# A change to a kernel

A Trainium2 kernel in Tile. Each change is traced through the code before it is run; then its result is given, and at the end why.

## The inputs

From the reference program:

~~~python
D_MODEL = 1024
BATCH = 1
SEQ = 512
DEPTH = 1
MEM_LEN = 256
HEAD_DIM = 64
CONV_CH = D_MODEL // 4
ATTN_HEADS = (3 * D_MODEL // 4) // HEAD_DIM
ATTN_WIDTH = ATTN_HEADS * HEAD_DIM
MIX_WIDTH = CONV_CH + ATTN_WIDTH
IN_WIDTH = 2 * CONV_CH + 3 * ATTN_WIDTH
CONV_KERNEL = 31
DILATED_BRANCHES = ((128, 1), (512, 4), (2048, 16))
ROPE_THETA = 10000.0
MEM_HEADS = 4
MEM_HEAD_DIM = D_MODEL // MEM_HEADS
N_GROUPS = 4
EXPERTS_PER_GROUP = 8
N_EXPERTS = N_GROUPS * EXPERTS_PER_GROUP
TOP_K = 2
EXPERT_FF = D_MODEL // 2
DISPATCH_BLOCK = 256
NORM_EPS = 1e-6
LN_EPS = 1e-5
kernel_name = 'hybrid_conv_dilated_attn_hmoe_encoder'
_drawn_inputs = setup_inputs
def setup_inputs(seed: int = 0) -> dict:
    key = jax.random.key(seed)
    ks = jax.random.split(key, 26)
    f32 = jnp.float32
    D = D_MODEL
    def nrm(k, shape, scale):
        return jax.random.normal(k, shape, f32) * scale
    def gain(k, shape):
        return 1.0 + 0.02 * jax.random.normal(k, shape, f32)
    return {
        'x': jax.random.normal(ks[0], (BATCH, SEQ, D), f32),
        'mem': jax.random.normal(ks[1], (BATCH, MEM_LEN, D), f32),
        'positions': jnp.arange(SEQ, dtype=jnp.int32),
        'mix_norm_g': gain(ks[2], (DEPTH, D)),
        'w_in': nrm(ks[3], (DEPTH, D, IN_WIDTH), D ** -0.5),
        'conv_dw_w': nrm(ks[4], (DEPTH, CONV_KERNEL, CONV_CH), CONV_KERNEL ** -0.5),
        'conv_dw_b': nrm(ks[5], (DEPTH, CONV_CH), 0.02),
        'conv_ln_g': gain(ks[6], (DEPTH, CONV_CH)),
        'conv_ln_b': nrm(ks[7], (DEPTH, CONV_CH), 0.02),
        'conv_out_g': gain(ks[8], (DEPTH, CONV_CH)),
        'attn_out_g': gain(ks[9], (DEPTH, ATTN_WIDTH)),
        'w_out': nrm(ks[10], (DEPTH, MIX_WIDTH, D), MIX_WIDTH ** -0.5),
        'xattn_norm_g': gain(ks[11], (DEPTH, D)),
        'mem_norm_g': gain(ks[12], (DEPTH, D)),
        'w_xq': nrm(ks[13], (DEPTH, D, D), D ** -0.5),
        'w_xk': nrm(ks[14], (DEPTH, D, D), D ** -0.5),
        'w_xv': nrm(ks[15], (DEPTH, D, D), D ** -0.5),
        'w_xo': nrm(ks[16], (DEPTH, D, D), D ** -0.5),
        'moe_norm_g': gain(ks[17], (DEPTH, D)),
        'w_group': nrm(ks[18], (DEPTH, D, N_GROUPS), D ** -0.5),
        'b_group': nrm(ks[19], (DEPTH, N_GROUPS), 0.01),
        'w_router': nrm(ks[20], (DEPTH, D, N_EXPERTS), D ** -0.5),
        'b_router': nrm(ks[21], (DEPTH, N_EXPERTS), 0.01),
        'w1': nrm(ks[22], (DEPTH, N_EXPERTS, D, EXPERT_FF), D ** -0.5),
        'w3': nrm(ks[23], (DEPTH, N_EXPERTS, D, EXPERT_FF), D ** -0.5),
        'w2': nrm(ks[24], (DEPTH, N_EXPERTS, EXPERT_FF, D), EXPERT_FF ** -0.5),
        'final_norm_g': gain(ks[25], (D,)),
    }
def setup_inputs(seed=0):
    import zlib
    import numpy as np
    out = dict(_drawn_inputs(seed))
    spreads = {}
    factors = {'conv_ln_g': 3.106,
     'conv_ln_b': 4.205,
     'conv_out_g': 3.412,
     'attn_out_g': 2.676,
     'xattn_norm_g': 8.0,
     'mem_norm_g': 7.333,
     'b_group': 28.408,
     'b_router': 46.112,
     'final_norm_g': 7.909,
     'moe_norm_g': 8.0}
    for name, (base, spread) in spreads.items():
        noise = np.random.default_rng([zlib.crc32(name.encode()), seed]).standard_normal(out[name].shape)
        drawn = base * np.exp(spread * noise) if base else spread * noise
        out[name] = __import__('jax').numpy.asarray(drawn.astype(out[name].dtype))
    for name, factor in factors.items():
        out[name] = (out[name] * factor).astype(out[name].dtype)
    return out
~~~

## The kernel

This version passes the check below. Parts that the changes do not touch are left out, as marked.

~~~python
from contextlib import ExitStack, contextmanager, nullcontext
import numpy as np
import concourse.bass as bass
import concourse.tile as tile
from concourse import mybir
F32 = mybir.dt.float32
F32R = mybir.dt.float32r
I32 = mybir.dt.int32
BF = mybir.dt.bfloat16
AF = mybir.ActivationFunctionType
ALU = mybir.AluOpType
AX = mybir.AxisListType
PSUM = bass.MemoryType.PSUM
S = 512
D = 1024
NT = S // 128
DC = D // 128
# ... lines 18 to 23 left out
NE = 32
NG = 4
FF = 512
CAP = 64
# ... lines 28 to 30 left out
V_XA, V_MEM, V_MOE, V_DW, V_DB, V_LG, V_LB, V_CO, V_AO, V_FN, V_MIX, V_N = 0, 8, 16, 24, 86, 88, 90, 92, 94, 100, 108, 116
# ... lines 32 to 48 left out
    for _ in range(5):
# ... lines 50 to 54 left out
def rows(ap, n):
    return bass.AP(tensor=ap.tensor, offset=ap.offset, ap=[[0, 128], [1, n]])
def rows2(ap):
    return bass.AP(tensor=ap.tensor, offset=ap.offset, ap=[[2, 128], [256, 4], [1, 2]])
def swapped(c):
    return c & 4 | (c & 1) << 1 | c >> 1 & 1
class K:
# ... lines 62 to 67 left out
        if self.dbg is not None and name in self.dbg:
            self.nc.sync.dma_start(self.dbg[name], ap)
    def ps(self, tag, shape=(128, 512), dt=F32):
        return self.psum.tile(list(shape), dt, tag=tag, name=f"ps_{tag}", bufs=self.PSB[tag])
    def copy(self, out, in_):
        self.flip ^= 1
        if self.flip:
            self.nc.scalar.activation(out, in_, AF.Copy)
        else:
            self.nc.vector.tensor_copy(out, in_)
# ... lines 78 to 93 left out
    def queued(self):
# ... lines 95 to 97 left out
        last = {}
        E = mybir.EngineType
        for i in traced[n:]:
            if i.engine in (E.PE, E.Activation, E.DVE, E.Pool) and not isinstance(i, mybir.InstDMACopy):
                if i.engine in last:
                    self.tc.add_manual_dep(i, last[i.engine].name, mybir.DependencyInfo(
                        mybir.DependencyClass.NoSync, mybir.DependencyReason.DATA), reason="queued")
                last[i.engine] = i
    def mm(self, *args, **kw):
        ins = self.nc.tensor.matmul(*args, **kw)
        return self.tc.keep_in_program_order(ins) if self.ordered else ins
# ... lines 109 to 111 left out
    def mm3(self, out, lhs, rhs, first, last):
        mm = self.mm
        (lh, ll), (rh, rl) = lhs, rhs
        mm(out, lh, rh, start=first, stop=False)
        mm(out, lh, rl, start=False, stop=False)
        mm(out, ll, rh, start=False, stop=last)
# ... lines 118 to 128 left out
            hi = pool.tile([128, 4, 256], F32R, name="whi", tag="whi")
            lo = pool.tile([128, 4, 256], F32R, name="wlo", tag="wlo")
# ... lines 131 to 151 left out
    def setup(self, ctx):
        nc, tc, a = self.nc, self.tc, self.a
        self.PSB = {"pj": 2, "tr": 2, "s": 2, "o": 1, "m": 1}
        self.psum = ctx.enter_context(tc.tile_pool(name="psum", bufs=1, space=PSUM))
        cp = self.cp = ctx.enter_context(tc.tile_pool(name="consts", bufs=1))
# ... lines 157 to 162 left out
        self.inv, self.ident, self.slot = early[:, 0:32], early[:, 32:160], early[:, C_SLOT - C_INV:C_W - C_INV]
        self.ones = cp.tile([128, 128], F32, name="ones")
        self.mhalf = cp.tile([128, 8], F32, name="mhalf")
        self.VT = cp.tile([128, V_N], F32, name="vt")
# ... lines 167 to 215 left out
    def begin(self):
# ... lines 217 to 232 left out
        self.hT = (hi, lo)
# ... lines 234 to 239 left out
        def turned(ps, t):
            for c in (0, 4, 1, 5, 2, 6, 3, 7):
                i = (c // 4) * 2 + t % 2
                nc.tensor.transpose(ps[c % 4][:, i * 128:i * 128 + 128], xs[:, t, c * 128:c * 128 + 128], self.ident)
        def part(ps, g, c):
            p = ps[c % 4][:, (c // 4) * 256:(c // 4) * 256 + 256]
            sl = slice(g * 256, g * 256 + 256)
            self.split(p, hi[:, c, sl], lo[:, c, sl], scale=self.VT[:, V_MIX + c:V_MIX + c + 1])
        def products(g, out, k, which):
            for i in range(2):
                (lh, ll), (rh, rl) = self.tok(self.hT, k, 2 * g + i), w(k)
# ... lines 251 to 255 left out
        with self.queued():
            p = self.ps("pj")
            for i in range(WARM):
                nc.tensor.matmul(p, warm, warm[:].unsqueeze(1).to_broadcast([128, 4, 128]), start=True, stop=True)
            ps = [self.ps(tag) for tag in ("tr", "s", "tr", "s")]
            out = [self.ps("pj") for _ in range(2)]
# ... lines 262 to 274 left out
            ps = [self.ps(tag) for tag in ("o", "m", "tr", "s")]
            out += [self.ps(tag) for tag in ("tr", "s")]
# ... lines 277 to 304 left out
    def tok(self, T, k, t):
        sl = slice(t * 128, t * 128 + 128)
        hi, lo = T
        return hi[:, k, sl], (lo[k // 4][:, k % 4, sl] if isinstance(lo, list) else lo[:, k, sl])
    def conv_products(self):
# ... lines 310 to 316 left out
        for t in range(NT):
            dg = self.at.tile([128, 128], F32, name="dg", tag="ru")
            nc.vector.tensor_scalar(dg, self.ident, self.rs0[:, t:t + 1], 0.5, op0=ALU.mult, op1=ALU.mult)
            nc.tensor.matmul(p[:, t * 128:t * 128 + 128], self.ones, dg, start=True, stop=True)
# ... lines 321 to 323 left out
        for m in range(2):
            p = self.ps("pj")
            for k in range(DC):
                self.mm3(p, wg(k, m * 128, m * 128 + 128), (self.hT[0][:, k, :], self.hT[1][:, k, :]), k == 0, k == DC - 1)
# ... lines 328 to 331 left out
        for m in range(2):
            p = self.ps("pj")
            for k in range(DC):
                self.mm3(p, wa(k, m * 128, m * 128 + 128), (self.hT[0][:, k, :], self.hT[1][:, k, :]), k == 0, k == DC - 1)
            nc.vector.tensor_tensor(self.cpad[:, m, 15:15 + S], p, sg[:, m, :], op=ALU.mult)
    def conv_depthwise(self):
        nc = self.nc
        self.cacc = self.cv.tile([128, 2, S], F32, name="sg")
        w = lambda k, m: self.VT[:, V_DW + 2 * k + m:V_DW + 2 * k + m + 1]
        b = lambda m: self.VT[:, V_DB + m:V_DB + m + 1]
# ... lines 342 to 361 left out
    def conv_finish(self):
# ... lines 363 to 365 left out
        for t in range(NT):
            p = self.ps("m")
            for m in range(2):
                nc.tensor.transpose(p[:, m * 128:m * 128 + 128], self.cacc[:, m, t * 128:t * 128 + 128], self.ident)
# ... lines 370 to 378 left out
        for m in range(2):
            p = self.ps("m")
            for t in range(NT):
                nc.tensor.transpose(p[:, t * 128:t * 128 + 128], z[t][:, m * 128:m * 128 + 128], self.ident)
            nc.vector.tensor_scalar(zz2[:, m, :], p, self.VT[:, V_LG + m:V_LG + m + 1], self.VT[:, V_LB + m:V_LB + m + 1],
                                    op0=ALU.mult, op1=ALU.add)
        for m in range(2):
# ... lines 386 to 388 left out
            self.split(zz2[:, m, :], hi[:, m, :], lo[:, m, :], scale=self.VT[:, V_CO + m:V_CO + m + 1])
# ... lines 390 to 400 left out
    def project_pair(self, j):
        w = self.pair_weights(j)
        out = []
        for t in range(NT):
            p = self.ps("pj")
            for k in range(DC):
                self.mm3(p[:, 0:256], self.tok(self.hT, k, t), w(k), k == 0, k == DC - 1)
            out.append(self.rotated(p, t))
        return out
    def rotated(self, p, t):
# ... lines 411 to 414 left out
        cos = self.cs[:, t, :].unsqueeze(1).to_broadcast([128, 8, 32])
        sin = self.sn[:, t, :].unsqueeze(1).to_broadcast([128, 8, 32])
# ... lines 417 to 423 left out
    def project_v(self, g, w=None):
        w = w or self.v_weights(g)
        out = []
        for t in range(NT):
            p = self.ps("pj")
            for k in range(DC):
                self.mm3(p[:, 0:256], self.tok(self.hT, k, t), w(k), k == 0, k == DC - 1)
            v = self.at.tile([128, 256], F32, name="v", bufs=8)
            self.nc.scalar.activation(v, p[:, 0:256], AF.Copy, scale=self.rs0[:, t:t + 1])
            out.append(v)
        return out
    def pair_operands(self, qr):
        nc = self.nc
        own = (slice(0, 64), slice(64, 128))
# ... lines 438 to 440 left out
        for src, hi in ((0, qs), (2, ks)):
            p = self.ps("tr")
            for t in range(NT):
                nc.tensor.transpose(p[:, t * 128:t * 128 + 128], qr[t][:, src:src + 2, :].rearrange("p x f -> p (x f)"),
                                    self.ident)
            for i in range(2):
                a, b = own[i], own[1 - i]
                nc.scalar.activation(hi[i][a, :], p[a, :], AF.Copy)
                if src == 0:
                    nc.vector.tensor_tensor(hi[i][b, :], p[a, :], hi[i][a, :].bitcast(F32), op=ALU.subtract)
                else:
                    nc.scalar.activation(hi[i][b, :], p[a, :], AF.Copy)
                    nc.vector.tensor_tensor(kl[i][a, :], p[a, :], hi[i][a, :].bitcast(F32), op=ALU.subtract)
        return [(qs[i], ks[i], kl[i]) for i in range(2)]
    def low_keys(self):
# ... lines 456 to 458 left out
        for i in range(2):
            b = slice(64 - 64 * i, 128 - 64 * i)
# ... lines 461 to 483 left out
    def head_transposed(self, ws):
        pt = []
        for t in range(NT):
            p2 = self.ps("tr")
            for kt in range(NT):
                self.nc.tensor.transpose(p2[:, kt * 128:kt * 128 + 128], ws[t][:, kt * 128:kt * 128 + 128], self.ident)
            if t % 2 == 0:
                pt.append(self.at.tile([128, NT, 256], F32, name="pt", bufs=4))
            self.copy(pt[-1][:, :, (t % 2) * 128:(t % 2) * 128 + 128], p2.rearrange("p (a b) -> p a b", a=NT))
        return pt
    def attend_out(self, j, pts, v):
# ... lines 495 to 503 left out
        self.split(o, self.aT[0][:, 2 + j, :], self.aT[1][:, 2 + j, :], scale=self.VT[:, V_AO + j:V_AO + j + 1])
# ... lines 505 to 513 left out
    def column_sums(self, src, name):
        p = self.ps("m")
        for t in range(NT):
            self.nc.tensor.matmul(p[:, t:t + 1], src[:, t * 128:t * 128 + 128], self.ones[:, 0:1], start=True, stop=True)
# ... lines 518 to 520 left out
    def mem_transposed(self):
        nc = self.nc
        m = [self.wst.tile([128, D], F32, name="mem", tag="wst") for _ in range(2)]
# ... lines 524 to 530 left out
        self.rsqrt(rs, ss, 1.0 / D, 1e-6)
        for t in range(2):
            nc.scalar.activation(m[t], m[t], AF.Copy, scale=rs[:, t:t + 1])
        for c in range(DC):
            p = self.ps("m")
            for t in range(2):
                nc.tensor.transpose(p[:, t * 128:t * 128 + 128], m[t][:, c * 128:c * 128 + 128], self.ident)
            self.split(p[:, 0:ML], T[:, 0, c, :], T[:, 1, c, :], scale=self.VT[:, V_MEM + c:V_MEM + c + 1])
        self.memT = T
    def mem_keys(self):
        T = self.memT
        self.KT = self.act.tile([128, 2, DC, ML], F32R, name="KmT", tag="act")
        for u in range(4):
            w = self.wunit([(self.a["w_xk"][0], u * 256, 256)])
            for m in range(2):
                p = self.ps("pj")
# ... lines 547 to 549 left out
    def mem_values(self, u):
        T = self.memT
        if u == 0:
            self.Vm = self.act.tile([128, 2, 2, D], F32R, name="Vm", tag="act")
        w = self.wunit([(self.a["w_xv"][0], u * 256, 256)])
        for t in range(2):
            p = self.ps("pj")
# ... lines 557 to 560 left out
    def mix_unit(self, u, w, t, at={}):
        nc = self.nc
        p = self.ps(("pj", "s")[t % 2])
# ... lines 564 to 569 left out
    def cross_unit(self, u, w, t, at={}):
        p = self.ps(("pj", "s")[t % 2])
# ... lines 572 to 577 left out
    def residual(self, name, unit, tiles, pool, before=None):
# ... lines 579 to 587 left out
        tiles(lambda u, t, at={}: unit(u, w[u - 2], t, at), drop)
    def half_transposed(self, t, b, tag, between=None):
        p = self.ps(tag)
        for c in range(4):
            if c == 2 and between:
                between()
# ... lines 594 to 599 left out
    def mix_out(self, pool):
# ... lines 601 to 603 left out
        lo = [self.xk.tile([128, 4, S], F32R, name="h2T_lo", tag="x8", bufs=4) for _ in range(2)]
        ss = self.sf.tile([128, NT, 2], F32, name="ss2", bufs=1)
        def half_done(t, b):
            p = self.half_transposed(t, b, "tr")
            sl = slice(t * 128, t * 128 + 128)
            self.split(p, hi[:, b * 4:b * 4 + 4, sl], lo[b][:, :, sl])
# ... lines 610 to 623 left out
        self.rsqrt(self.rs2, self.rs2, 1.0 / D, 1e-6)
# ... lines 625 to 628 left out
    def cross_queries(self, h):
# ... lines 630 to 633 left out
        ps = [self.ps(tag) for tag in (("o", "m") if h == 0 else ("pj", "pj"))]
        n = 2 if h == 0 else 1
        for i in range(n):
            sl = slice(i * S // n, (i + 1) * S // n)
            for m in range(2):
                for k in range(DC):
                    self.mm3(ps[m][:, sl], w(k, m * 128, m * 128 + 128),
                             (self.h2T[0][:, k, sl], self.h2T[1][k // 4][:, k % 4, sl]), k == 0, k == DC - 1)
# ... lines 642 to 644 left out
    def cross_softmax(self, h):
        nc = self.nc
        pw = []
        for t in range(NT):
            p = self.ps("s")
            for c in range(2):
                cc = 2 * h + c
                q, sl = self.qT[h // 2], slice(t * 128, t * 128 + 128)
                qq = (q[:, 0, cc % 4, sl], q[:, 1, cc % 4, sl])
# ... lines 654 to 666 left out
    def cross_turned(self, pw):
        nc = self.nc
        pts = []
        for kt in range(2):
            p = self.ps("tr")
            for t in range(NT):
                nc.tensor.transpose(p[:, t * 128:t * 128 + 128], pw[t][:, kt * 128:kt * 128 + 128], self.ident)
# ... lines 674 to 678 left out
    def cross_values(self, h, pts):
        if h == 0:
            self.oT = [self.xk.tile([128, 2, DC, 128], F32R, name="oT", tag="x8", bufs=4) for _ in range(NT)]
# ... lines 682 to 690 left out
    def cross_out(self, loads):
# ... lines 692 to 696 left out
        self.G = self.xm.tile([128, NT, NE], F32, name="G")
        self.M = self.xm.tile([128, NT, NE], BF, name="M")
        self.RK = self.xm.tile([128, NT, NE], F32, name="RK")
        lgs = self.rt.tile([128, NT, 36], F32, name="lg", bufs=1)
        hTs, logits, ranks = {}, {}, {}
        def turned(t, b, between=None):
            p = self.half_transposed(t, b, "tr", between)
            hTs[t, b] = hT = self.rh.tile([128, 4, 128], F32, name="hmT")
            copied = nc.scalar.activation(hT, p, AF.Copy)
            with self.behind(copied):
                self.half_squares(self.rw, t, b, ss)
        def routed(t, b):
            hT = hTs.pop((t, b))
            if b == 0:
                logits[t] = self.ps(("m", "o")[t % 2])
            for k in range(4):
                self.mm(logits[t][:, 0:36], hT[:, k, :], self.wr[:, b * 4 + k, :], start=b == 0 and k == 0,
                        stop=b == 1 and k == 3)
            if b == 1:
                self.oT[t] = None
                self.hm.append(self.xk.tile([128, 2, D], F32R, name="hm", tag="x8", bufs=4))
                ranks[t] = self.route_tile(t, logits.pop(t), ss, rs, lgs)
        def tiles(unit, drop):
            do = lambda f, *args: (lambda: f(*args))
            rank = lambda t: ranks[t]()
            with self.in_order():
# ... lines 723 to 736 left out
                add, self.gathered = self.first_gather()
# ... lines 738 to 750 left out
    def route_tile(self, t, p, ss, rs, lgs):
# ... lines 752 to 757 left out
        self.rsqrt(r, r, 1.0 / D, 1e-6)
        lg = lgs[:, t, :]
        V.scalar_tensor_tensor(lg, p[:, 0:36], r, self.br, op0=ALU.mult, op1=ALU.add)
        rev = self.C[:, C_REV - C_LT:C_REV - C_LT + NE]
        gl, el = lg[:, 0:NG], lg[:, NG:NG + NE]
        def keys(v, m, n, name):
            k, key = one(name + "k"), row(name + "key", n)
            V.scalar_tensor_tensor(key, v, m, rev[:, 0:n], op0=ALU.is_equal, op1=ALU.mult)
# ... lines 766 to 774 left out
        em = row("em", NE)
        by_group = lambda v: v.rearrange("p (g e) -> p g e", g=NG)
        masked(by_group(em), by_group(el), pen[:].unsqueeze(2).to_broadcast([128, NG, NE // NG]), m1)
        key1, k1 = keys(em, m1, NE, "a")
        no1 = row("no1", NE)
        V.tensor_scalar(no1, key1, k1, -2.0 * BIG, op0=ALU.is_equal, op1=ALU.mult)
        masked(em, em, no1, m2)
        key2, k2 = keys(em, m2, NE, "b")
        oh2 = row("oh2", NE)
        V.tensor_scalar(oh2, key2, k2, None, op0=ALU.is_equal)
        M = self.M[:, t, :]
        V.scalar_tensor_tensor(M, no1, 0.0, oh2, op0=ALU.is_lt, op1=ALU.add)
        with self.tc.high_priority(offset=-60 if t < NT - 1 else 0):
            h = self.xacc[:, t, :]
            for b in range(2):
                c = slice(b * 512, b * 512 + 512)
# ... lines 791 to 795 left out
                else:
                    hn = self.rh.tile([128, 512], F32, name="hn", tag="hmT")
                    nc.scalar.activation(parts(hn[:]), turned, AF.Copy, scale=r)
# ... lines 799 to 813 left out
        def rank():
            p = self.ps(("m", "o")[t % 2])
            for t0 in range(t):
                self.mm(p[:, 0:NE], self.onesb, self.M[:, t0, :], start=t0 == 0, stop=False)
            self.mm(p[:, 0:NE], self.LTb, M, start=t == 0, stop=True)
            V.scalar_tensor_tensor(self.RK[:, t, :], p[:, 0:NE], 1.0, M, op0=ALU.add, op1=ALU.mult)
        return rank
    def counts(self):
        nc = self.nc
        p = self.ps("o")
        for t in range(NT):
            nc.tensor.matmul(p[:, 0:NE], self.onesb, self.M[:, t, :], start=t == 0, stop=t == NT - 1)
        cm = self.xm.tile([128, 1], F32, name="cm")
        nc.vector.tensor_reduce(cm, p[:, 0:NE], AX.X, ALU.max)
# ... lines 828 to 831 left out
    def load(self, count=1):
        for _ in range(count):
            n = self.loaded
            while n in FIRST:
                n += 1
            if n >= len(PIECES):
                return
            self.loaded = n + 1
            left = len(PIECES) - n
            if left > 4:
                self.fetch(n, self.region(n))
            elif left == 1:
                for j in range(2):
                    for k in range(4):
                        c0 = 512 + j * 256
                        w = self.a["w2"][0, NE - 2:NE, k * 128:k * 128 + 128, c0:c0 + 256]
                        self.nc.sync.dma_start(self.last_piece(j, k), w.rearrange("e p f -> p e f"))
    def fetch(self, n, to):
        pr, kind, k, e = PIECES[n]
        if e is None:
            w = self.a["w2"][0, 2 * pr:2 * pr + 2, k * 128:k * 128 + 128, 0:512].rearrange("e p f -> p e f")
            self.nc.sync.dma_start(to, w)
            return
        w = self.a[("w1", "w3", "w2")[kind]][0, 2 * pr + e]
        if kind < 2:
# ... lines 857 to 860 left out
    def load_first(self, i):
        n = FIRST[i]
        self.first[n] = to = self.wsp.tile([128, 2, 512], F32, name="first", tag=("whi", "wlo")[i > 1])
        self.fetch(n, to[:])
    def region(self, n):
        return self.ring[(n - sum(f < n for f in FIRST)) % len(self.ring)]
    def piece(self, *which):
        n = PIECES.index(which)
        return self.first.pop(n)[:] if n in FIRST else self.region(n)
    def last_piece(self, j, k):
        r = self.region(len(PIECES) - 4 + 2 * j + k // 2)
        return r[:, k % 2, :].rearrange("p (e f) -> p e f", e=2)
    def hot(self, oh, d, t):
        self.nc.vector.tensor_tensor(oh[:, t, :].rearrange("p (e s) -> p e s", s=CAP),
                                     self.iota[:].unsqueeze(1).to_broadcast([128, 4, CAP]),
                                     self.RK[:, t, 4 * d:4 * d + 4].unsqueeze(2).to_broadcast([128, 4, CAP]), op=ALU.is_equal)
    def take(self, p, oh, cc, t, start, stop):
        for i in range(2):
            self.mm(p[:, cc % 2 * 256:cc % 2 * 256 + 256], self.hm[t][:, i, cc * 128:cc * 128 + 128], oh[:, t, :],
                    start=start and i == 0, stop=stop and i == 1)
    def put(self, xT, p, cc):
        g = self.gmo[:, swapped(cc):swapped(cc) + 1]
        src = p[:, cc % 2 * 256:cc % 2 * 256 + 256]
        if cc // 2 % 2:
            self.nc.scalar.activation(xT[cc // 4][:, cc % 4, :], src, AF.Copy, scale=g)
        else:
            self.nc.vector.tensor_scalar(xT[cc // 4][:, cc % 4, :], src, g, None, op0=ALU.mult)
    def slots(self):
        return (self.mr.tile([128, NT, 4 * CAP], F32R, name="onehot", bufs=1),
                lambda: [self.wsp.tile([128, 4, 4 * CAP], F32, name="xT", tag="whi") for _ in range(2)])
    def first_gather(self):
        oh, xT = self.slots()
        ps = [self.ps(tag) for tag in ("tr", "s", "s", "tr")]
        def add(t, chunks=range(DC)):
            if chunks[0] == 0:
                self.hot(oh, 0, t)
            for cc in chunks:
                self.take(ps[cc // 2], oh, cc, t, t == 0 and cc % 2 == 0, t == NT - 1 and cc % 2 == 1)
        def end():
            x = xT()
            put = lambda chunks: [self.put(x, ps[cc // 2], cc) for cc in chunks]
            def rest():
                add(NT - 1, range(DC // 2, DC))
                put(range(DC // 2, DC))
# ... lines 905 to 912 stand in the diff
                    self.take(p, oh, cc, t, t == 0, t == NT - 1)
            for cc in (2 * b, 2 * b + 1):
                self.put(xT, p, cc)
    def by_expert(self):
        nc = self.nc
        p = self.ps("m")
        for t in range(NT):
            self.turn(p[0:NE, t * 128:t * 128 + 128], self.RK[:, t, :])
        self.RT = self.mx.tile([128, S], BF, name="rkT")
        nc.gpsimd.memset(self.RT, 0.0)
        nc.vector.tensor_copy(self.RT[0:NE, :], p[0:NE, :])
        self.idb = self.mx.tile([128, NE], BF, name="idb")
        nc.vector.tensor_copy(self.idb, self.ident[:, 0:NE])
        self.Ghl = self.mx.tile([128, NT, NE // 4, 2, 4], F32R, name="ghl")
        for t in range(NT):
            G = self.G[:, t, :].rearrange("p (d e) -> p d e", e=4)
            self.split(G, self.Ghl[:, t, :, 0, :], self.Ghl[:, t, :, 1, :])
    def slot_gates(self, d, oh):
        gt = self.sm.tile([128, 2], F32, name="gt", bufs=2)
        for j in range(2):
            p = self.ps(("o", "m")[j])
            for t in range(NT):
                self.mm(p[:, 0:8], oh[:, t, j * 128:j * 128 + 128], self.Ghl[:, t, d].rearrange("p i e -> p (i e)"),
                        start=t == 0, stop=t == NT - 1)
            for i in range(2):
                q, e = slice(i * 64, i * 64 + 64), 2 * j + i
# ... lines 939 to 988 stand in the diff
                for i in range(2):
                    self.mm(ps[h][i * 64:i * 64 + 64, :], hT[:, k, i * 64:i * 64 + 64], w[i][:, h, :],
                            start=k == 0, stop=k == 3)
            self.load(2)
        out = []
        for h in range(2):
            ys = self.wsp.tile([128, 2, 512], F32R, name="ys", tag="wlo")
            self.gated(ys, ps[h], gt, 512)
            out.append(ys)
        return out
    def gated(self, ys, p, gt, n, before=None):
        nc = self.nc
        nc.scalar.activation(ys[:, 0, 0:n], p[:, 0:n], AF.Copy, scale=gt)
        if before:
            before()
        nc.vector.scalar_tensor_tensor(ys[:, 1, 0:n], p[:, 0:n], gt, ys[:, 0, 0:n].bitcast(F32), op0=ALU.mult,
                                       op1=ALU.subtract)
    def outputs(self, w, hT, gt, n, ys, before=None):
        p = self.ps("s")
        for k in range(4):
            for i in range(2):
                self.mm(p[i * 64:i * 64 + 64, 0:n], hT[:, k, i * 64:i * 64 + 64], w(i, k),
# ... lines 1011 to 1016 stand in the diff
            then(t)
    def scatter_tile(self, t, parts, c0, n, tags):
        ops = [(ct, ys[:, i, 0:n]) for ct, ys in parts for i in range(2)]
        p = self.ps(tags[t % len(tags)])
        for j, (ct, y) in enumerate(ops):
# ... lines 1022 to 1065 stand in the diff
            w = ((lambda e, k: self.piece(pr, 2, k, None)[:, e, :]) if j == 0 else
                 (lambda e, k: self.last_piece(j - 1, k)[:, e, :]))
            ys = self.outputs(w, hT, gt, c1 - c0, y2[j % 2], before)
            return [(ct, ys)], c0, c1 - c0, ("o", "m", "tr", "tr")
        steps = {0: [(0, 0)], 1: [(1, 0)], 2: [(0, 1), (2, 0), (1, 1)],
# ... lines 1071 to 1076 stand in the diff
        with self.queued():
            last = out(2, lambda: self.scatter_tile(0, *todo))
            for t in range(1, NT):
                self.scatter_tile(t, *todo)
            self.finish_part(0, 0, 512, [NT - 1])
            self.finish_part(1, 512, 768, range(NT))
# ... lines 1083 to 1100 stand in the diff
        nc = self.nc
        for t in tiles:
            x = self.xacc[:, t, c0:c1]
            nc.scalar.activation(self.fj[:, 0:c1 - c0], x, AF.Square, scale=1.0 / 32.0,
                                 accum_out=self.fss[:, t, j:j + 1])
            if j == 0:
                nc.gpsimd.tensor_tensor(self.fo[t][:, 0:512], x, self.fg[:, 0:512], op=ALU.mult)
    def finish_step(self, step, t):
        nc = self.nc
        x, r, s2 = self.xacc[:, t, 768:D], self.frs[:, t:t + 1], self.fss[:, t, 2:3]
        if step == 0:
            nc.vector.tensor_tensor_reduce(self.fk[:, 0:256], x, x, 1.0 / D, 1e-6, ALU.mult, ALU.add, s2)
        elif step == 1:
            nc.vector.tensor_scalar(r, s2, self.fss[:, t, 0:1], self.fss[:, t, 1:2], op0=ALU.add, op1=ALU.add)
            nc.gpsimd.tensor_tensor(r, r, self.mhalf[:, 0:1], op=ALU.pow)
        else:
            fo = self.fo[t]
            nc.scalar.activation(fo[:, 0:512], fo[:, 0:512], AF.Copy, scale=r)
            nc.vector.scalar_tensor_tensor(fo[:, 512:D], self.xacc[:, t, 512:D], r, self.fg[:, 512:D],
                                           op0=ALU.mult, op1=ALU.mult)
            nc.sync.dma_start(self.a["out"][0, t * 128:t * 128 + 128, :], fo)
    def overflow(self, pool):
        nc, tc, a = self.nc, self.tc, self.a
        go = pool.tile([128, NT, NE], F32, name="go")
        hT = self.act.tile([128, DC, S], F32, name="ohT", tag="act")
        for t in range(NT):
            nc.vector.scalar_tensor_tensor(go[:, t, :], self.RK[:, t, :], CAP + 0.5, self.G[:, t, :],
                                           op0=ALU.is_ge, op1=ALU.mult)
            h = pool.tile([128, D], F32, name="oh")
            nc.vector.tensor_tensor(h, self.hm[t][:, 0, :].bitcast(F32), self.hm[t][:, 1, :].bitcast(F32), op=ALU.add)
            for b in range(2):
                p = self.ps("tr")
                for c in range(4):
                    cc = b * 4 + c
                    nc.tensor.transpose(p[:, c * 128:c * 128 + 128], h[:, cc * 128:cc * 128 + 128], self.ident)
                for c in range(4):
                    cc = swapped(b * 4 + c)
                    nc.vector.tensor_scalar(hT[:, cc, t * 128:t * 128 + 128], p[:, c * 128:c * 128 + 128],
                                            self.gmo[:, cc:cc + 1], None, op0=ALU.mult)
        with tc.For_i(0, NE, 1) as e:
            w1 = self.act.tile([128, DC, FF], F32, name="ow1", tag="act")
            w3 = self.act.tile([128, DC, FF], F32, name="ow3", tag="act")
            w2 = pool.tile([128, FF // 128, D], F32, name="ow2")
# ... lines 1144 to 1152 left out
            for f in range(FF // 128):
                ps = []
                for w, tag in ((w1, "pj"), (w3, "s")):
                    p = self.ps(tag)
                    for k in range(DC):
                        nc.tensor.matmul(p, w[:, k, f * 128:f * 128 + 128], hT[:, k, :], start=k == 0, stop=k == DC - 1)
                    ps.append(p)
                nc.scalar.activation(sT[:, f, :], ps[0], AF.Silu)
                nc.vector.tensor_tensor(sT[:, f, :], sT[:, f, :], ps[1], op=ALU.mult)
            for t in range(NT):
                for nh in range(2):
                    p = self.ps("pj")
# ... lines 1165 to 1169 left out
    def finish(self, pool):
        nc = self.nc
        fg = pool.tile([128, D], F32, name="ofg")
        nc.sync.dma_start(fg, rows(self.a["final_norm_g"], D))
        for t in range(NT):
            o = pool.tile([128, D], F32, name="fo", bufs=1)
            ss = self.sm.tile([128, 1], F32, name="nss", bufs=2)
            rs = self.sm.tile([128, 1], F32, name="nrs", bufs=2)
            nc.scalar.activation(o, self.xacc[:, t, :], AF.Square, accum_out=ss)
            self.rsqrt(rs, ss, 1.0 / D, 1e-6)
            nc.vector.scalar_tensor_tensor(o, self.xacc[:, t, :], rs, fg, op0=ALU.mult, op1=ALU.mult)
            nc.sync.dma_start(self.a["out"][0, t * 128:t * 128 + 128, :], o)
    def run(self, ctx):
        nc, tc, a = self.nc, self.tc, self.a
        self.sm = ctx.enter_context(tc.tile_pool(name="small", bufs=2))
# ... lines 1185 to 1187 left out
        self.wsp = sctx.enter_context(tc.tile_pool(name="wsp", bufs=4))
# ... lines 1189 to 1191 left out
        with tc.tile_pool(name="conv", bufs=1, side="right") as self.cv, \
                tc.tile_pool(name="att", bufs=2, side="right") as self.at:
# ... lines 1194 to 1196 left out
            nc.gpsimd.memset(self.ones, 1.0)
# ... lines 1198 to 1242 left out
        self.xacc = xm.tile([128, NT, D], F32, name="xacc")
        with tc.tile_pool(name="w2", bufs=2, side="right") as w2:
            self.mix_out(w2)
        self.qT = {}
        with tc.tile_pool(name="xp", bufs=2, side="right") as self.xp:
# ... lines 1248 to 1263 left out
        region = lambda pool, n, tag=None: pool.tile([128, n, 2, 512], F32, name="ring", tag=tag or "ring")
# ... lines 1265 to 1268 left out
        self.rh = rctx.enter_context(tc.tile_pool(name="rows", bufs=2, side="right"))
# ... lines 1270 to 1273 left out
        nc.sync.dma_start(self.wr[:, :, NG:NG + NE], a["w_router"][0].rearrange("(k p) e -> p k e", p=128))
        nc.sync.dma_start(self.br[:, 0:NG], rows(a["b_group"], NG))
        nc.sync.dma_start(self.br[:, NG:NG + NE], rows(a["b_router"], NE))
        nc.gpsimd.tensor_tensor(self.wr, self.wr, self.VT[:, V_MOE:V_MOE + 8].unsqueeze(2).to_broadcast([128, DC, 36]),
                                op=ALU.mult)
        self.C = rt.tile([128, C_INV - C_LT], F32, name="cst", bufs=1)
        nc.sync.dma_start(self.C, a["const"][:, C_LT:C_INV])
        self.iota = xm.tile([128, CAP], F32, name="iota")
        nc.sync.dma_start(self.iota, a["const"][:, C_IOTA:C_IOTA + CAP])
        self.onesb = xm.tile([128, 128], BF, name="onesb")
        nc.gpsimd.memset(self.onesb, 1.0)
        self.LTb = rt.tile([128, 128], BF, name="ltb", bufs=1)
        nc.gpsimd.tensor_copy(self.LTb, self.C[:, 0:128])
        self.ring, self.loaded, self.first, self.halves = [], 0, {}, {}
        for pool, n, tag in ((r1, RING1, None),) + ((self.act, 4, "act"),) * 5:
            self.add_regions(region(pool, n, tag))
        for i in range(len(self.ring)):
            self.load()
        def loads(i):
            if i == 0:
                for _ in range(3):
                    self.add_regions(region(self.wst, 1, "wst"))
                    self.load()
            else:
                for k in ((0, 1, 2, 3), (4, 5))[i - 1]:
                    self.load_first(k)
        self.cross_out(loads)
        rctx.close()
        wctx.close()
        self.mx = mctx.enter_context(tc.tile_pool(name="mx", bufs=1))
        for i in range(RING2):
# ... lines 1305 to 1316 stand in the diff
        sctx.close()
        with tc.If(count > CAP):
            with tc.tile_pool(name="over", bufs=1) as pool:
                self.overflow(pool)
                self.finish(pool)
# ... lines 1322 to 1333 stand in the diff
NAMES = ["x", "mem", "positions", "mix_norm_g", "w_in", "conv_dw_w", "conv_dw_b", "conv_ln_g", "conv_ln_b",
         "conv_out_g", "attn_out_g", "w_out", "xattn_norm_g", "mem_norm_g", "w_xq", "w_xk", "w_xv", "w_xo",
         "moe_norm_g", "w_group", "b_group", "w_router", "b_router", "w1", "w3", "w2", "final_norm_g"]
def build(tc, a, dbg=None):
    with ExitStack() as ctx:
        k = K(tc, a, dbg)
        k.setup(ctx)
        k.run(ctx)
        k.dump("VT", k.VT[:])
        k.dump("cs", k.cs[:])
        k.dump("sn", k.sn[:])
HAS_OUT = True
def kernel(**inputs):
    import concourse.bacc as bacc
    from concourse.bass_utils import run_bass_kernel_spmd
    nc = bacc.Bacc("TRN2", target_bir_lowering=False, num_devices=1)
    arrays, a = {}, {}
    for name in NAMES + ["const"]:
        v = constants() if name == "const" else np.ascontiguousarray(inputs[name])
        arrays[f"in_{name}_dram"] = v
        a[name] = nc.dram_tensor(f"in_{name}_dram", v.shape, mybir.dt.from_np(v.dtype), kind="ExternalInput").ap()
    a["out"] = nc.dram_tensor("out_0_dram", (1, S, D), F32, kind="ExternalOutput").ap()
    with tile.TileContext(nc, schedule_with_timeline_sim=True) as tc:
        build(tc, a)
    r = run_bass_kernel_spmd(nc, [arrays], core_ids=[0])
    return r.results[0]["out_0_dram"]
~~~

## The check

Each version is built for the chip and then run in the instruction-level simulator with its race detector on. The run must end, and the outputs must be finite and agree with the reference within bounds. A version can fail by a data race, a semaphore race, a deadlock, NaN or inf, wrong values, a read of memory that it has not written, or a refusal by the build. The simulator fills memory that was never written with NaN and refuses most reads of bytes that still belong to an earlier tile. Tile gives a tile its slot at its first write; tiles of one tag take their slots in the order in which the code first writes them, while other ready work may be reordered; a deadlock over slots is found when the kernel is built.

## Change 1, to the kernel above

~~~diff
--- before.py
+++ after.py
@@ -905,8 +905,8 @@
             put(range(DC // 2))
             return oh, x, rest
         return add, end
-    def gather4(self, d, oh, xT):
-        for b, tag in enumerate(("s", "s", "pj", "pj")):
+    def gather4(self, d, oh, xT, tags):
+        for b, tag in tags:
             p = self.ps(tag)
             for cc in (2 * b, 2 * b + 1):
                 for t in range(NT):
@@ -939,50 +939,55 @@
                 self.nc.scalar.activation(gt[q, j:j + 1], p[q, e:e + 1], AF.Copy)
                 self.nc.vector.tensor_tensor(gt[q, j:j + 1], gt[q, j:j + 1], p[q, 4 + e:5 + e], op=ALU.add)
         return gt
-    def one_hots(self, pr, ct):
+    def ranks_spread(self, pr):
+        p = self.ps("tr")
         for i in range(2):
+            e = 2 * pr + i
+            self.mm(p[i * 64:i * 64 + 64, :], self.idb[:, e:e + 1].to_broadcast([128, 64]), self.RT, start=True, stop=True)
+        return p
+    def one_hots(self, d, tag):
+        ct = self.wsp.tile([128, 2, 512], F32R, name="ct", tag=tag)
+        ps = [self.ranks_spread(2 * d + j) for j in range(2)]
+        for j in range(2):
+            self.nc.vector.tensor_scalar(ct[:, j, :], ps[j], self.slot, None, op0=ALU.is_equal)
+        return ct
+    def experts_up(self, pr, xT, tag, rest=None):
+        nc = self.nc
+        j, s0 = pr % 2, pr % 2 * 128
+        hs = [self.ps(tag) for _ in range(2)]
+        for k2 in range(DC // 2):
+            if rest is not None and k2 == 1:
+                rest()
+            for kind in range(2):
+                w = [self.piece(pr, kind, k2, e) for e in range(2)]
+                for k in (2 * k2, 2 * k2 + 1):
+                    for i in range(2):
+                        self.mm(hs[kind][i * 64:i * 64 + 64, :],
+                                xT[k // 4][:, swapped(k) % 4, s0 + i * 64:s0 + i * 64 + 64], w[i][:, k % 2, :],
+                                start=k == 0, stop=k == DC - 1)
+                self.load(sum(PIECES.index((pr, kind, k2, e)) not in FIRST for e in range(2)))
+                del w
+        if j == 0:
+            self.sl = self.wsp.tile([128, 2, 512], F32, name="sl", tag="whi")
+        sl = self.sl[:, j, :]
+        nc.scalar.activation(sl, hs[0], AF.Silu)
+        nc.vector.tensor_tensor(sl, sl, hs[1], op=ALU.mult)
+    def hidden_turned(self, pairs):
+        for pr in pairs:
+            j, d = pr % 2, pr // 2
+            if j == 0:
+                self.eT[d % 2] = self.wsp.tile([128, 2, 512], F32, name="eT", tag=("whi", "wlo")[d % 2])
             p = self.ps("tr")
-            e = 2 * pr + i
-            self.mm(p, self.idb[:, e:e + 1].to_broadcast([128, 128]), self.RT, start=True, stop=True)
-            q = slice(i * 64, i * 64 + 64)
-            self.nc.vector.tensor_scalar(ct[q, :], p[q, :], self.slot[q, :], None, op0=ALU.is_equal)
-    def experts_up(self, d, xT, rest=None):
-        nc = self.nc
-        for j in range(2):
-            pr, s0 = 2 * d + j, j * 128
-            hs = [self.ps(("pj", "s")[j]) for _ in range(2)]
-            for k2 in range(DC // 2):
-                if rest is not None and j == 0 and k2 == 1:
-                    rest()
-                for kind in range(2):
-                    w = [self.piece(pr, kind, k2, e) for e in range(2)]
-                    for k in (2 * k2, 2 * k2 + 1):
-                        for i in range(2):
-                            self.mm(hs[kind][i * 64:i * 64 + 64, :],
-                                    xT[k // 4][:, swapped(k) % 4, s0 + i * 64:s0 + i * 64 + 64], w[i][:, k % 2, :],
-                                    start=k == 0, stop=k == DC - 1)
-                    self.load(sum(PIECES.index((pr, kind, k2, e)) not in FIRST for e in range(2)))
-                    del w
-            if j == 0:
-                self.sl = self.wsp.tile([128, 2, 512], F32, name="sl", tag="whi")
-            sl = self.sl[:, j, :]
-            nc.scalar.activation(sl, hs[0], AF.Silu)
-            nc.vector.tensor_tensor(sl, sl, hs[1], op=ALU.mult)
-    def hidden_turned(self):
-        if self.eT is None:
-            self.eT = self.wsp.tile([128, 2, 512], F32, name="eT", tag="whi")
-        for j in range(2):
-            p = self.ps("pj")
             for c in range(4):
                 self.turn(p[:, c * 128:c * 128 + 128], self.sl[:, j, c * 128:c * 128 + 128])
-            self.copy(self.eT[:, j, :], p)
-        self.sl = None
-    def hidden(self, j):
-        return self.eT[:, j, :].rearrange("p (a b) -> p a b", a=4)
+            self.copy(self.eT[d % 2][:, j, :], p)
+            if j == 1:
+                self.sl = None
+    def hidden(self, pr):
+        return self.eT[pr // 2 % 2][:, pr % 2, :].rearrange("p (a b) -> p a b", a=4)
     def experts_down(self, pr, gt):
-        j = pr % 2
-        hT = self.hidden(j)
-        ps = [self.ps(tag) for tag in (("tr", "tr"), ("o", "m"))[j]]
+        hT = self.hidden(pr)
+        ps = [self.ps(tag) for tag in ("o", "m")]
         for k in range(4):
             w = [self.piece(pr, 2, k, e) for e in range(2)]
             for h in range(2):
@@ -1011,6 +1016,9 @@
                         start=k == 0, stop=k == 3)
         self.gated(ys, p, gt, n, before)
         return ys
+    def scatter_pair(self, ct, ys, tags):
+        for i in range(2 * NT):
+            self.scatter_tile(i % NT, [(ct, ys[i // NT])], i // NT * 512, 512, tags[i:i + 1])
     def scatter(self, parts, c0, n, tags, then=lambda t: None):
         for t in range(NT):
             self.scatter_tile(t, parts, c0, n, tags)
@@ -1022,44 +1030,59 @@
             self.mm(p[:, 0:n], ct[:, t * 128:t * 128 + 128], y, start=j == 0, stop=j == len(ops) - 1)
         xs = self.xacc[:, t, c0:c0 + n]
         self.nc.vector.tensor_tensor(xs, xs, p[:, 0:n], op=ALU.add)
-    def experts(self, oh, xT, rest):
-        self.sl = self.eT = None
+    def experts(self, gathered):
+        self.sl, self.eT = None, [None, None]
+        oh, xT, rest = gathered
+        gathered.clear()
+        near, far = ("s", "s", "pj", "pj", "tr", "tr", "s", "s"), ("s", "s", "tr", "tr", "o", "m", "s", "s")
+        end = ("pj", "pj", "tr", "tr", "o", "m", "pj", "pj")
         with self.in_order():
-            gt, ys = None, []
-            for d in range(NE // 4):
-                self.experts_up(d, xT, rest if d == 0 else None)
-                last = d == NE // 4 - 1
+            gt = None
+            for d in range(NE // 4 - 1):
+                self.experts_up(2 * d, xT, "pj", rest)
+                rest = None
+                self.experts_up(2 * d + 1, xT, "s")
                 if d == 0:
                     now = self.slot_gates(0, oh)
+                for t in range(NT):
+                    self.hot(oh, d + 1, t)
                 if d:
-                    ys = [self.experts_down(2 * d - 2 + j, gt[:, j:j + 1]) for j in range(2)]
-                gt = now
-                self.hidden_turned()
-                if not last:
-                    for t in range(NT):
-                        self.hot(oh, d + 1, t)
-                    self.gather4(d + 1, oh, xT)
+                    ct = self.one_hots(d - 1, "wlo")
+                    ys = self.experts_down(2 * d - 2, gt[:, 0:1])
+                self.gather4(d + 1, oh, xT, ((0, "pj"), (1, "pj")))
+                self.hidden_turned((2 * d, 2 * d + 1))
+                nxt = self.slot_gates(d + 1, oh)
                 if d:
-                    ct = self.wsp.tile([128, 2, 512], F32R, name="ct", tag="whi")
-                    for j in range(2):
-                        self.one_hots(2 * d - 2 + j, ct[:, j, :])
-                if not last:
-                    now = self.slot_gates(d + 1, oh)
+                    self.scatter_pair(ct[:, 0, :], ys, near)
+                    ys = None
+                    ys = self.experts_down(2 * d - 1, gt[:, 1:2])
+                    self.eT[(d - 1) % 2] = None
+                self.gather4(d + 1, oh, xT, ((2, "pj"), (3, "pj")))
                 if d:
-                    for h in range(2):
-                        self.scatter([(ct[:, j, :], ys[j][h]) for j in range(2)], h * 512, 512, ("tr", "o", "tr", "m"))
+                    self.scatter_pair(ct[:, 1, :], ys, far)
                     ys = ct = None
+                gt, now = now, nxt
+            n = NE // 2 - 4
+            self.experts_up(n + 2, xT, "pj")
+            ct = self.one_hots(n // 2, "wlo")
+            ys = self.experts_down(n, gt[:, 0:1])
+            self.hidden_turned((n + 2,))
+            self.scatter_pair(ct[:, 0, :], ys, near)
+            ys = None
+            ys = self.experts_down(n + 1, gt[:, 1:2])
+            self.eT[n // 2 % 2] = None
+            self.experts_up(n + 3, xT, "s")
             xT = None
-            ct = self.wsp.tile([128, 2, 512], F32R, name="ct", tag="whi")
-            for j in range(2):
-                self.one_hots(NE // 2 - 2 + j, ct[:, j, :])
-            y = self.experts_down(NE // 2 - 2, gt[:, 0:1])
-            for h in range(2):
-                self.scatter([(ct[:, 0, :], y[h])], h * 512, 512, ("tr", "o", "tr", "m"))
-        self.experts_last(NE // 2 - 1, self.hidden(1), ct[:, 1, :], gt[:, 1:2])
-    def experts_last(self, pr, hT, ct, gt):
+            self.scatter_pair(ct[:, 1, :], ys, end)
+            ys = ct = None
+            self.hidden_turned((n + 3,))
+            ct = self.one_hots(n // 2 + 1, "whi")
+            ys = self.experts_down(n + 2, now[:, 0:1])
+        self.experts_last(n + 3, self.hidden(n + 3), ct[:, 1, :], now[:, 1:2],
+                          lambda: self.scatter_pair(ct[:, 0, :], ys, end))
+    def experts_last(self, pr, hT, ct, gt, between):
         self.finish_begin()
-        y2 = [self.wsp.tile([128, 2, 512], F32R, name="y2", tag="wlo") for _ in range(2)]
+        y2 = [self.wsp.tile([128, 2, 512], F32R, name="y2", tag="whi") for _ in range(2)]
         groups = [(0, 512), (512, 768), (768, 1024)]
         def out(j, before=None):
             c0, c1 = groups[j]
@@ -1071,6 +1094,7 @@
                  3: [(0, 2), (2, 1), (1, 2), (0, 3), (2, 2), (1, 3), (2, 3)]}
         with self.in_order():
             first = out(0)
+            between()
             todo = out(1)
             self.scatter(*first)
         self.finish_part(0, 0, 512, range(NT - 1))
@@ -1083,18 +1107,11 @@
             self.scatter(*last, lambda t: [self.finish_step(*s) for s in steps.get(t, ())])
     def finish_begin(self):
         nc = self.nc
-        r = [self.region(PIECES.index((NE // 2 - 3, 2, k, e))) for k in range(4) for e in range(2)]
-        flat = [v.rearrange("p a b -> p (a b)") for v in r[0:6]]
-        self.fg, dg, self.fo = flat[0], flat[1], flat[2:6]
+        r = [self.region(PIECES.index((NE // 2 - 1, 0, k, e))) for k in range(4) for e in range(2)]
+        flat = [v.rearrange("p a b -> p (a b)") for v in r[0:5]]
+        self.fg, self.fo = flat[0], flat[1:5]
         self.fj, self.fk = r[6][:, 0, :], r[6][:, 1, :]
-        for i in range(2):
-            p = self.ps("pj")
-            for c in range(4):
-                d = dg[:, i * 512 + c * 128:i * 512 + c * 128 + 128]
-                v = V_FN + i * 4 + c
-                nc.vector.tensor_scalar(d, self.ident, self.VT[:, v:v + 1], None, op0=ALU.mult)
-                nc.tensor.matmul(p[:, c * 128:c * 128 + 128], self.ones, d, start=True, stop=True)
-            nc.scalar.activation(self.fg[:, i * 512:i * 512 + 512], p, AF.Copy)
+        nc.sync.dma_start(self.fg, rows(self.a["final_norm_g"], D))
         self.fss = self.xm.tile([128, NT, 3], F32, name="fss")
         self.frs = self.sm.tile([128, NT], F32, name="frs", bufs=1)
     def finish_part(self, j, c0, c1, tiles):
@@ -1305,12 +1322,11 @@
             r2 = mctx.enter_context(tc.tile_pool(name=f"ring2_{i}", bufs=1))
             self.add_regions(region(r2, 1))
             self.load()
-        oh, xT, rest = self.gathered()
+        gathered = list(self.gathered())
         self.counts()
         count = nc.values_load(self.cnt[0:1, 0:1], min_val=0, max_val=S)
         self.by_expert()
-        self.experts(oh, xT, rest)
-        del oh, xT, rest
+        self.experts(gathered)
         self.sl = self.eT = None
         self.ring = self.fo = self.fg = self.fj = self.fk = None
         mctx.close()
@@ -1322,12 +1338,13 @@
 WARM = 8
 RING1, RING2 = 4, 2
 FIRST = (15, 28, 29, 30, 31, 32)
-PIECES = []
-for _d in range(NE // 4 + 1):
-    if _d < NE // 4:
-        PIECES += [(2 * _d + j, kind, k, e) for j in range(2) for k in range(4) for kind in range(2) for e in range(2)]
-    if _d > 0:
-        PIECES += [(2 * _d - 2 + j, 2, k, e) for j in range(2) for k in range(4) for e in range(2)]
+UP = lambda pr: [(pr, kind, k, e) for k in range(4) for kind in range(2) for e in range(2)]
+DOWN = lambda pr: [(pr, 2, k, e) for k in range(4) for e in range(2)]
+PIECES = UP(0) + UP(1)
+for _p in range(2, NE // 2 - 2, 2):
+    PIECES += UP(_p) + UP(_p + 1) + DOWN(_p - 2) + DOWN(_p - 1)
+_p = NE // 2 - 4
+PIECES += UP(_p + 2) + DOWN(_p) + DOWN(_p + 1) + UP(_p + 3) + DOWN(_p + 2) + DOWN(_p + 3)
 PIECES[-8:] = [(NE // 2 - 1, 2, k, None) for k in range(8)]
 KDVE = 19
 TA, TB, TC = 2, 5, 6
~~~

### Trace

1. The diff, hunk by hunk.
- `gather4` takes (chunk pair, PSUM tag) from the caller.
- `ranks_spread` and `one_hots`: two 64-partition matmuls into one "tr" tile per pair; `ct` gets a caller-chosen tag. `experts_up` handles one pair. `eT` becomes two tiles, "whi" for even d and "wlo" for odd d, turned through "tr". `experts_down` always uses "o" and "m".
- `scatter_pair`: eight scatter tiles, one PSUM tag each.
- `experts` is reordered, with gate tiles `gt`, `now`, `nxt`; `y2` moves to "whi".
- `between()` is called after `out(0)`.
- `finish_begin` takes the regions of pieces (15, 0, k, e) and loads `fg` by DMA.
- `run` passes `gathered` as a list.
- `PIECES` is reordered at the end.

2. Order of `PIECES` against consumption. UP has 16 pieces and DOWN has 8. UP(0), UP(1) fill 0–31. Six rounds of 48 (p = 2..12) fill 32–319. Then UP(14) 320–335, DOWN(12) 336–343, DOWN(13) 344–351, UP(15) 352–367, DOWN(14) 368–375, the last eight 376–383. Loop trip d consumes UP(2d), UP(2d+1), DOWN(2d−2), DOWN(2d−1); the tail consumes 14 up, 12 down, 13 down, 15 up, 14 down. The two orders agree. `FIRST` indices 15, 28–31 and 32 still fall in UP(0), UP(1) and UP(2).

3. `ranks_spread`. The output `p[i * 64:i * 64 + 64, :]` is [64, 512] fp32, one bank. The stationary operand is `idb[:, e:e + 1]` broadcast to [128, 64] bf16 in SBUF, the moving one is `RT` [128, 512]; `by_expert` writes both earlier. The two matmuls write different quadrants, each with `start=True`. The Trainium skill, "PSUM — Partial Sum Buffer", states that the zero region covers only the quadrants a matmul writes, so neither disturbs the other. The compare then reads all 128 partitions against `self.slot`, all of them written. Two "tr" tiles are live against `"tr": 2`.

4. Tag "whi", `bufs=4` in `wsp`. At the start it holds pieces 15 and 28 and two `xT` tiles. `sl` is first written after UP(0), which frees piece 15. `eT[0]` is written after UP(1), which frees piece 28. At d = 1 the new `sl` replaces the one read in `hidden_turned` of d = 0. At d = 2, `eT[0]` replaces the tile last read by `experts_down(1)` in trip 1. In the tail `xT`, `sl` and `eT[0]` are gone before `ct` and the two `y2` need three slots. The peak is four.

5. Tag "wlo". Pieces 29–32 are consumed by the end of UP(2). Trip 1 holds `ct`, two `ys` and `eT[1]`: four. The second `ys` pair follows the `near` scatter, which is the last reader of the first pair. Trip 2 holds `eT[1]`, `ct` and two `ys`. The tail holds `ct`, two `ys`, `eT[1]` of d = 7. No fifth tile is ever required.

6. The gate tiles. `slot_gates` keeps `gt = self.sm.tile([128, 2], F32, name="gt", bufs=2)`; the diff does not touch that line. How many gate tiles are live at once?
- d = 0: `now = self.slot_gates(0, oh)` takes slot A (G0). `nxt = self.slot_gates(1, oh)` takes slot B (G1). Then `gt, now = now, nxt` gives gt = G0, now = G1.
- d = 1: `experts_down(0, gt[:, 0:1])` reads G0. `nxt = self.slot_gates(2, oh)` asks for G2. After it, `experts_down(2 * d - 1, gt[:, 1:2])` reads G0 again. G1 is first read in trip 2.
So G2's first write finds both slots held, and G0 is the earlier to end. In the old order `gt = now` followed both `experts_down` calls and preceded the next `slot_gates`, so only two were live.

7. Can the scheduler postpone the write of G2 until G0 is released? The chain, at d = 1:
- `slot_gates(2)` with j = 0 takes `p = self.ps("o")`, and `"o": 1` gives one slot. Its matmuls write it.
- That tile's readers are `activation(gt[q, j:j + 1], p[q, e:e + 1], AF.Copy)` and the add after it. The activation is G2's first write and needs a "gt" slot.
- G0's last readers are in `gated(ys, ps[h], gt, 512)` of `experts_down(1)`, which read `ps[0]`, an "o" tile, and `ps[1]`, an "m" tile.
- That "o" tile comes later in the code than the one in `slot_gates(2)`. Tiles of one tag are first written in code order, so it needs the single slot that `slot_gates(2)` holds.
G2 waits on G0's release, G0 waits on the "o" tile of `experts_down(1)`, and that tile waits on the reads that write G2. Freeing G1 is no way out, because its readers in trip 2 also need later "o" tiles. The cycle does not depend on timing, and it is a deadlock over slots.

8. Other PSUM tags in a loop trip. `hs` takes two "pj", then two "s", each released by the Silu and multiply. `gather4` takes "pj" twice per call, and `put` reads each tile out. In `near` and `far` each tile is read by its own add into `xacc`; the "o" and "m" tiles in `far` follow `gated`, which frees them. These rotate without a second cycle.

9. Data order on `oh` and `xT`. `hot(oh, d + 1, t)` follows `slot_gates(0, oh)` at d = 0, and `nxt` reads the one-hots of d + 1. Both `gather4` halves write `xT` after the two `experts_up` calls of trip d and before those of trip d + 1. In the tail `gt` is G6 for pairs 12 and 13, and `now` is G7 for 14 and 15. The indices match.

10. `finish_begin`. `fg` is the region of piece 352 and `fo` those of 353, 356, 357, 360. `last_piece` uses the regions of 380–383. The body of `add_regions` is left out. If each `region(pool, n)` adds n entries, the ring has 4 + 20 + 3 + 2 = 29, so 352 and 381 share a region, as do 353 and 382. The DMA into `self.fg` would then overwrite w2 columns that `out(1)` reads later. This rests on an unseen count and would show only as wrong values at the end of a run.

11. Weighing. Steps 2 to 5, 8 and 9 close. Step 10 is a possible fault in values, conditional on the ring length, and needs a completed build. Step 7 is certain on every schedule: three gate tiles are live against `bufs=2`, tied in a cycle through the one "o" slot at d = 1. The forecast is that the build finds this slot deadlock before anything is simulated.

Verdict before the run: it deadlocks (chance of passing: 4 in 100).

### Result

The version deadlocked.

~~~text
DeadlockException: Deadlock detected!
Tile gt_6615 (needed by I-6621, InstActivation from kernel.py::939) is waiting for a slot of tag 'gt' (without tag= or offset=, a tile's tag is its name) of pool 'small' (bufs=2); all of that tag's slots are held by gt_6284, gt_6358.
Tile ps_o_6666 (needed by I-6668, InstMatmult from kernel.py::107) is waiting for a slot of tag 'o' of pool 'psum' (bufs=1); all of that tag's slots are held by ps_o_6616.
If the tiles on a line above must be live at the same time, raise bufs= for their tag or give some of them another tag.
  line 1373, in kernel: with tile.TileContext(nc, schedule_with_timeline_sim=True) as tc:
~~~

## Trying a fix

Steps 6 and 7 found it: gt_6284 and gt_6358 are G0 and G1, gt_6615 is G2, and ps_o_6616 blocks ps_o_6666 of `experts_down(1)`. Three overlapping gate tiles need three slots. Step 10's likely overlap is mended too: `finish_begin` shall use pieces 356 onward, avoiding 352 and 353.

~~~diff
--- before.py
+++ after.py
@@ -929,5 +929,5 @@
             self.split(G, self.Ghl[:, t, :, 0, :], self.Ghl[:, t, :, 1, :])
     def slot_gates(self, d, oh):
-        gt = self.sm.tile([128, 2], F32, name="gt", bufs=2)
+        gt = self.sm.tile([128, 2], F32, name="gt", bufs=3)
         for j in range(2):
             p = self.ps(("o", "m")[j])
@@ -1109,7 +1109,7 @@
         nc = self.nc
         r = [self.region(PIECES.index((NE // 2 - 1, 0, k, e))) for k in range(4) for e in range(2)]
-        flat = [v.rearrange("p a b -> p (a b)") for v in r[0:5]]
+        flat = [v.rearrange("p a b -> p (a b)") for v in r[3:8]]
         self.fg, self.fo = flat[0], flat[1:5]
-        self.fj, self.fk = r[6][:, 0, :], r[6][:, 1, :]
+        self.fj, self.fk = r[2][:, 0, :], r[2][:, 1, :]
         nc.sync.dma_start(self.fg, rows(self.a["final_norm_g"], D))
         self.fss = self.xm.tile([128, NT, 3], F32, name="fss")
~~~

G2 can be written beside G0 and G1, which frees the "o" slot; G3 takes G0's slot after `experts_down(1)`. The third slot costs 8 bytes of data per partition, a small space risk. With 29 regions, pieces 356 to 365 share none with the pending 376 to 383, so `fg`, `fo`, `fj` and `fk` leave those weights intact. An unseen slot cycle among the wide tiles remains the main risk, though the counts of steps 4 and 5 hold. Chance of passing: 84 in 100.

The patched version passed the check.

The run confirms that three `gt` slots end the deadlock. The move to pieces 356 to 365 rests on the left-out `add_regions`, and no run tested it alone. The patch cures the fault for the check; the patched version was not run on a chip. It gives up no part of the reorder, only a little SBUF. By the code, calling `slot_gates(d + 1, oh)` after the second `experts_down` would also leave only two gate tiles live, at the cost of that part of the new order; this was not run.

## Why change 1 failed

The rule comes from the check's description: a tile gets its slot at its first write, and the tiles of one tag are first written in code order.

The `bufs=2` line also stood in the earlier passing kernel. There both `experts_down` calls came before the next `slot_gates`, so only two gate tiles were live.

On a chip. The build stops while the instructions are being ordered, so no program exists and nothing reaches a chip.

The trace in hindsight. Steps 6 and 7 decided it, and they hold.

Step 10 rested on the left-out `add_regions` for its ring of 29, and step 3 on left-out lines for `self.slot`. The patched version does not keep the suspected overlap: `r[3:8]` and `r[2]` move `finish_begin` to pieces 356, 357, 360, 361, 364 and 365. With a ring of 29 their regions are not loaded again, since 356 + 29 = 385 exceeds the last index, 383. Whether pieces 352 and 353 would have given wrong values was not run. The passing run is consistent with the tag counts of steps 4, 5 and 8.

To carry over. When a reorder moves a tile's producer ahead of the last reader of an older tile of the same tag, recount the live tiles against `bufs`, small tiles on untouched lines included. If the count exceeds it, check whether the older tile's last reader needs anything that waits on the new tile's write, such as a slot of a full PSUM tag. If it does, and no other slot of the tag can come free either, the wait is a cycle; if not, the new tile is only written later.
